# A change to a kernel

A Trainium2 kernel in Tile for eight cores. Each change is traced through the code before it is run; then its result is given, and at the end why.

## The inputs

From the reference program:

~~~python
D_MODEL = 1024
BATCH = 1
SEQ = 256
DEPTH = 1
HEAD_DIM = 64
N_HEADS_MOBA = 8
N_HEADS_SB = 8
MOBA_WIDTH = N_HEADS_MOBA * HEAD_DIM
SB_WIDTH = N_HEADS_SB * HEAD_DIM
N_BRANCHES = 2
IN_WIDTH = 3 * MOBA_WIDTH + 3 * SB_WIDTH + N_BRANCHES * D_MODEL
MOBA_BLOCK = 256
MOBA_TOPK = 3
MOBA_Q_CHUNK = 16
SB_Q_BLOCK = 128
D_FF = 2816
CONV_WIDTH = 3
REL_BUCKETS = 32
REL_MAX_DIST = 128
NORM_EPS = 1e-6
NEG_INF = -1e30
kernel_name = 'hybrid_moba_stickbreaking_convffn_block'
_drawn_inputs = setup_float32
def setup_float32(seed: int = 0) -> dict:
    key = jax.random.key(0)
    ks = jax.random.split(key, 16)
    f32 = jnp.float32
    nrm = lambda k, shp, sc: jax.random.normal(k, shp, f32) * sc
    return {
        'x': nrm(ks[0], (BATCH, SEQ, D_MODEL), 1.0),
        'c': nrm(ks[1], (BATCH, D_MODEL), 1.0),
        'w_ada': nrm(ks[2], (DEPTH, D_MODEL, 6 * D_MODEL), D_MODEL ** -0.5),
        'b_ada': nrm(ks[3], (DEPTH, 6 * D_MODEL), 0.02),
        'g_mix': 1.0 + nrm(ks[4], (DEPTH, D_MODEL), 0.05),
        'w_in': nrm(ks[5], (DEPTH, D_MODEL, IN_WIDTH), D_MODEL ** -0.5),
        'w_br_moba': nrm(ks[6], (DEPTH, MOBA_WIDTH, D_MODEL), MOBA_WIDTH ** -0.5),
        'w_br_sb': nrm(ks[7], (DEPTH, SB_WIDTH, D_MODEL), SB_WIDTH ** -0.5),
        'w_out': nrm(ks[8], (DEPTH, D_MODEL, D_MODEL), D_MODEL ** -0.5),
        'rel_bias': nrm(ks[9], (N_HEADS_MOBA, REL_BUCKETS), 0.5),
        'g_ffn': 1.0 + nrm(ks[10], (DEPTH, D_MODEL), 0.05),
        'w_up': nrm(ks[11], (DEPTH, D_MODEL, 2 * D_FF), D_MODEL ** -0.5),
        'w_conv': nrm(ks[12], (DEPTH, CONV_WIDTH, 2 * D_FF), CONV_WIDTH ** -0.5),
        'b_conv': nrm(ks[13], (DEPTH, 2 * D_FF), 0.02),
        'w_down': nrm(ks[14], (DEPTH, D_FF, D_MODEL), D_FF ** -0.5),
        'g_final': 1.0 + nrm(ks[15], (D_MODEL,), 0.05),
    }
def setup_float32(seed=0):
    import zlib
    import numpy as np
    out = dict(_drawn_inputs(seed))
    spreads = {}
    factors = {'b_conv': 4.883}
    for name, (base, spread) in spreads.items():
        noise = np.random.default_rng([zlib.crc32(name.encode()), seed]).standard_normal(out[name].shape)
        drawn = base * np.exp(spread * noise) if base else spread * noise
        out[name] = __import__('jax').numpy.asarray(drawn.astype(out[name].dtype))
    for name, factor in factors.items():
        out[name] = (out[name] * factor).astype(out[name].dtype)
    return out
def setup_inputs():
    return {k: jnp.asarray(v).astype(jnp.bfloat16) for k, v in setup_float32(0).items()}
~~~

## The kernel

This version passes the check below. Lines that stand in the diff are not repeated here, as marked.

~~~python
import math
import ml_dtypes
import numpy as np
import concourse.bass as bass
# ... lines 5 to 16 stand in the diff
        "c": (None, ALL),
        "w_ada": (None, ALL, None),
        "w_br_moba": (None, None, ALL),
        "w_br_sb": (None, None, ALL),
        "w_out": (None, None, ALL),
        "rel_bias": (ALL, None),
        "w_down": (None, ALL, None),
    }
def _bucket(n):
    n = np.maximum(np.asarray(n), 0)
    nf = np.maximum(n, 16).astype(np.float32)
    large = 16 + (np.log(nf / np.float32(16)) / math.log(8.0) * 16).astype(np.int32)
    return np.where(n < 16, n, np.minimum(large, 31))
def _hot():
    hot = np.zeros((33, 384))
    n = 255 - np.arange(384)
    b = _bucket(n)
    for bb in range(32):
# ... lines 35 to 56 stand in the diff
        return psp.tile([128, 512 if dt == F32 else 1024], dt, name=name, tag="ps")
    def after(inst, on):
        tc.add_manual_dep(
            inst.ins,
            on.ins.name,
            mybir.DependencyInfo(mybir.DependencyClass.Sync, mybir.DependencyReason.DATA),
            reason="pace",
        )
    mod1_all = S("mod1_all", [128, 8, 16], F32)
    mod2_all = S("mod2_all", [128, 8, 32], F32)
    oa_all = S("oa_all", [128, 4, 256])
    ob_all = S("ob_all", [128, 4, 256])
# ... lines 69 to 76 stand in the diff
    xt = S("xt", [128, 2, 1024])
    wq = S("wq", [128, 8, 6, 64])
    wg = S("wg", [128, 8, 2, 128])
    wbr = S("wbr", [128, 2, 4, 128])
# ... lines 81 to 142 stand in the diff
        ts(ce[:], ce[:], 1.0, None, ALU.add)
# ... lines 144 to 186 stand in the diff
                in_=win[:, bass.ds(pid * 128 + 3072 + j * 1024, 128)].rearrange("(k p) c -> p k c", p=128),
# ... lines 188 to 237 stand in the diff
                    vp[:, t * 128 : (t + 1) * 128],
                    hT[:, k, t * 128 : (t + 1) * 128],
                    wq[:, k, 4:6, :],
                    start=k == 0,
# ... lines 242 to 248 stand in the diff
        nc.vector.tensor_reduce(nm[:, 0:1], sp[:, 0:128], axis=AX.X, op=ALU.max, negate=True)
# ... lines 250 to 387 stand in the diff
            w = W3[i]
            u = P("up")
            for k in range(8):
                mm(u[0:w, 0:258], wu[:, k, g, i * 128 : i * 128 + w], h2[:, k, :], start=k == 0, stop=k == 7)
            return u
        def post(i, g, u):
            w = W3[i]
            zr = S(f"zr{i}{g}", [128, 258])
            tt(zr[0:w], u[0:w, 0:258], rs2[0:w], ALU.mult)
            bb = S(f"bb{i}{g}", [128, 1], F32)
            nc.gpsimd.tensor_scalar(
# ... lines 399 to 476 stand in the diff
~~~

## The check

Each version is built for the chip and then run in the instruction-level simulator with its race detector on. The run must end, and the outputs must be finite and agree with the reference within bounds. A version can fail by a data race, a semaphore race, a deadlock, NaN or inf, wrong values, a read of memory that it has not written, or a refusal by the build. The simulator fills memory that was never written with NaN and refuses most reads of bytes that still belong to an earlier tile. Tile gives a tile its slot at its first write; tiles of one tag take their slots in the order in which the code first writes them, while other ready work may be reordered; a deadlock over slots is found when the kernel is built.

## Change 1, to the kernel above

~~~diff
--- before.py
+++ after.py
@@ -5,12 +5,14 @@
 from concourse import mybir
 BF = mybir.dt.bfloat16
 F32 = mybir.dt.float32
+F32R = mybir.dt.float32r
 AF = mybir.ActivationFunctionType
 ALU = mybir.AluOpType
 AX = mybir.AxisListType
 ALL = ("core_a", "core_b", "hbm")
 EPS = 1e-6
 NEG = -1e30
+NSEM = 13
 LNEXP = "natural_log_exp_and_others"
 def input_shard_spec():
     return {
@@ -35,22 +37,45 @@
         hot[bb] = (b == bb) & (n >= 0)
     hot[32] = np.where(n < 0, NEG, 0.0)
     return hot.astype(ml_dtypes.bfloat16)
+def _sel():
+    base = np.zeros((128, 64))
+    for p in range(128):
+        base[p, 16 + p % 16] = 1.0
+    return base
+def _consts():
+    c = np.zeros((128, 64 + 128))
+    c[:, 0:64] = _sel()
+    c[:, 64:192] = (np.arange(128)[:, None] % 32) == (np.arange(128)[None, :] % 32)
+    return c.astype(ml_dtypes.bfloat16)
+def _bias_rows():
+    k = np.zeros((49, 48))
+    k[:48, :48] = np.eye(48) * 0.125
+    k[48, 8:16] = 0.125
+    k[48, 32:40] = 0.125
+    return k.astype(ml_dtypes.bfloat16)
 def kernel(tc, ins, outs):
     nc = tc.nc
-    hot_d = nc.inline_tensor(_hot(), name="khot")
-    eye8 = nc.inline_tensor(np.eye(8).astype(ml_dtypes.bfloat16), name="keye8")
+    consts = dict(
+        hot=nc.inline_tensor(_hot(), name="khot"),
+        eye8=nc.inline_tensor(np.eye(8).astype(ml_dtypes.bfloat16), name="keye8"),
+        sel=nc.inline_tensor(_consts(), name="ksel"),
+        brow=nc.inline_tensor(_bias_rows(), name="kbrow"),
+    )
     with (
         tc.sbuf_pool(name="sb", bufs=1) as sb,
-        tc.psum_pool(name="ps", bufs=8) as psp,
+        tc.psum_pool(name="ps", bufs=7) as psp,
+        tc.psum_pool(name="pw", bufs=1) as pwp,
         tc.manual_schedule(),
     ):
-        _body(tc, nc, ins, outs[0], sb, psp, hot_d, eye8)
-def _body(tc, nc, ins, out, sb, psp, hot_d, eye8):
+        _body(tc, nc, ins, outs[0], sb, psp, pwp, consts)
+def _body(tc, nc, ins, out, sb, psp, pwp, consts):
     mm = nc.tensor.matmul
     act = nc.scalar.activation
     ts = nc.vector.tensor_scalar
     tt = nc.vector.tensor_tensor
     stt = nc.vector.scalar_tensor_tensor
+    copy = nc.vector.tensor_copy
+    kw = dict(skip_group_check=True)
     def S(name, shape, dt=BF):
         return sb.tile(shape, dt, name=name)
     def P(name, dt=F32):
@@ -69,8 +94,8 @@
     m_all = S("m_all", [128, 8, 256])
     x1_all = S("x1_all", [128, 8, 256])
     ss_all = S("ss_all", [8, 256], F32)
-    y_all = S("y_all", [128, 8, 256])
-    f_all = S("f_all", [128, 8, 260])
+    y_all = S("y_all", [128, 2, 1024])
+    f_all = S("f_all", [128, 8, 256])
     ct = S("ct", [128, 1])
     hot = S("hot", [33, 384])
     wada = S("wada", [128, 6144])
@@ -81,62 +106,79 @@
     wo = S("wo", [128, 8, 128])
     wu = S("wu", [128, 8, 2, 352])
     wd = S("wd", [128, 3, 1024])
-    misc = S("misc", [72, 128])
+    bada = S("bada", [49, 128])
+    gm2 = S("gm2", [16, 128])
+    brow = S("brow", [49, 48])
     cw = S("cw", [8, 352])
     oh = S("oh", [128, 8])
     xo = S("xo", [128, 2, 128])
     rel = S("rel", [33, 1])
     hank = S("hank", [128, 256])
+    selt = S("selt", [128, 192])
+    gfin = S("gfin", [128, 256])
+    x1o = S("x1o", [128, 8, 32])
     x = ins["x"][0]
     win = ins["w_in"][0]
     wup = ins["w_up"][0]
     dma = nc.sync.dma_start
+    junkw = S("junkw", [128, 512])
+    nc.vector.memset(junkw[:], 0.0)
+    warm_ps = pwp.tile([128, 512], F32, name="warm", tag="pw")
+    def warm(n, c=512):
+        for _ in range(n):
+            mm(warm_ps[:, 0:c], junkw[:, 0:128], junkw[:, 0:c], start=True, stop=True)
+    nc.vector.memset(bada[:], 1.0)
     dma(out=ct[:], in_=ins["c"][0].rearrange("(p o) -> p o", o=1))
+    nc.scalar.dma_start(out=brow[:], in_=consts["brow"][:])
+    for t in range(2):
+        dma(out=wada[:, t * 1024 : (t + 1) * 1024], in_=ins["w_ada"][0][:, t * 1024 : (t + 1) * 1024])
+    nc.scalar.dma_start(out=bada[0:48, :], in_=ins["b_ada"][0].rearrange("(a b) -> a b", b=128))
     for t in range(2):
         dma(out=xt[:, t, :], in_=x[t * 128 : (t + 1) * 128, :])
-    for t in range(2):
-        dma(out=wada[:, t * 1024 : (t + 1) * 1024], in_=ins["w_ada"][0][:, t * 1024 : (t + 1) * 1024])
     pid = nc.sync.partition_id()
-    nc.gpsimd.dma_start(out=misc[0:48, :], in_=ins["b_ada"][0].rearrange("(a b) -> a b", b=128))
-    nc.gpsimd.dma_start(out=misc[48:56, :], in_=ins["g_mix"][0].rearrange("(a b) -> a b", b=128))
-    nc.gpsimd.dma_start(out=misc[56:64, :], in_=ins["g_ffn"][0].rearrange("(a b) -> a b", b=128))
-    nc.gpsimd.dma_start(out=misc[64:72, :], in_=ins["g_final"][:].rearrange("(a b) -> a b", b=128))
     nc.scalar.preload_act_table_set(LNEXP)
     ident_t = S("ident", [128, 128])
     ident = ident_t[:]
     anti = S("anti", [128, 128])
-    cum_f = S("cum_f", [128, 128], F32)
+    cum_f = S("cum_f", [128, 128], F32R)
+    cum_t = S("cum_t", [128, 128], F32)
     negm = S("negm", [128, 128])
     def tri(dst, fillin, op, fill, base, cm, step):
         nc.gpsimd.memset(dst[:], fillin)
         nc.gpsimd.affine_select(
             dst[:], dst[:], pattern=[[step, 128]], compare_op=op, fill=fill, base=base, channel_multiplier=cm
         )
+    nc.gpsimd.dma_start(out=gm2[0:8, :], in_=ins["g_mix"][0].rearrange("(a b) -> a b", b=128))
     tri(ident_t, 0.0, ALU.not_equal, 1.0, 0, 1, -1)
+    nc.gpsimd.dma_start(out=gm2[8:16, :], in_=ins["g_ffn"][0].rearrange("(a b) -> a b", b=128))
     nc.gpsimd.dma_start(out=rel[0:32, :], in_=ins["rel_bias"][0].rearrange("(p o) -> p o", o=1))
-    nc.gpsimd.dma_start(out=hot[:], in_=hot_d[:])
+    nc.gpsimd.dma_start(out=hot[:], in_=consts["hot"][:])
     epst = S("epst", [128, 1], F32)
     nc.vector.memset(epst[:], EPS)
     nc.vector.memset(rel[32:33, :], 1.0)
-    negones_f = S("negones_f", [128, 128], F32)
-    nc.vector.memset(negones_f[:], -1.0)
     ones_f = S("ones_f", [8, 128], F32)
     nc.vector.memset(ones_f[:], 1.0)
     ones_b = S("ones_b", [128, 128])
     nc.vector.memset(ones_b[:], 1.0)
     rs2 = S("rs2", [128, 258], F32)
     nc.vector.memset(rs2[:, 0:2], 1.0)
+    gmul = S("gmul", [128, 48], F32)
+    nc.vector.memset(gmul[:], 1.0)
+    neg_t = S("neg_t", [128, 128], F32)
+    nc.vector.memset(neg_t[:], -1.0)
+    negones = S("negones", [128, 128], F32R)
+    copy(negones[:], neg_t[:])
     with tc.collective(
         replica_groups=[list(range(8))],
         shared_outs=[t[:] for t in (mod1_all, mod2_all, oa_all, ob_all, m_all, x1_all, ss_all, y_all, f_all)],
-        sems=9,
+        sems=NSEM,
     ) as cc:
-        def bcast(k, dst, src, pat, **kw):
-            cc.remote_dma_broadcast_einops(dst, src, remote_sem=cc.sems[k], **kw, **pat)
+        def bcast(k, dst, src, **pat):
+            cc.remote_dma_broadcast_einops(dst, src, remote_sem=cc.sems[k], **pat)
             cc.wait_inc(cc.sems[k], 16, acquire=[dst])
             return cc.last_trigger
         tri(anti, 0.0, ALU.not_equal, 1.0, -127, 1, 1)
-        tri(cum_f, -1.0, ALU.is_ge, 0.0, 0, 1, -1)
+        tri(cum_t, -1.0, ALU.is_ge, 0.0, 0, 1, -1)
         tri(negm, NEG, ALU.is_ge, 0.0, 0, 1, -1)
         ce = S("ce", [128, 1], F32)
         act(ce[:], ct[:], AF.Exp, scale=-1.0)
@@ -144,43 +186,32 @@
         nc.vector.reciprocal(ce[:], ce[:])
         cact = S("cact", [128, 1])
         tt(cact[:], ct[:], ce[:], ALU.mult)
-        mp = P("miscT", BF)
-        nc.tensor.transpose(mp[:, 0:72], misc[:], ident[0:72, 0:72])
-        mcol = S("mcol", [128, 72], F32)
-        b8 = S("b8", [128, 48], F32)
-        junk = S("junk", [128, 1024])
-        junk2 = S("junk2", [128, 1024])
-        ss = S("ss", [128, 2], F32)
-        rs = S("rs", [128, 2], F32)
-        xn = S("xn", [128, 2, 1024])
-        act(junk[:], xt[:, 0, :], AF.Square, accum_out=ss[:, 0:1])
-        stt(junk2[:], xt[:, 1, :], 1.0, xt[:, 1, :], ALU.mult, ALU.mult, accum_out=ss[:, 1:2])
-        nc.vector.tensor_copy(mcol[:], mp[:, 0:72])
-        ts(b8[:], mcol[:, 0:48], 0.125, None, ALU.mult)
-        ts(b8[:, 8:16], mcol[:, 8:16], 1.0, 0.125, ALU.add, ALU.mult)
-        ts(b8[:, 32:40], mcol[:, 32:40], 1.0, 0.125, ALU.add, ALU.mult)
-        act(rs[:, 0:1], ss[:, 0:1], AF.Ln, scale=1.0 / 1024, bias=epst[:])
-        act(rs[:, 0:1], rs[:, 0:1], AF.Exp, scale=-0.5)
-        act(xn[:, 0, :], xt[:, 0, :], AF.Copy, scale=rs[:, 0:1])
-        act(rs[:, 1:2], ss[:, 1:2], AF.Ln, scale=1.0 / 1024, bias=epst[:])
-        act(rs[:, 1:2], rs[:, 1:2], AF.Exp, scale=-0.5)
-        ts(xn[:, 1, :], xt[:, 1, :], rs[:, 1:2], None, ALU.mult)
+        warm(9)
+        gp1 = P("gmT", BF)
+        nc.tensor.transpose(gp1[:, 0:16], gm2[:], ident[0:16, 0:16])
+        copy(gmul[:, 8:16], gp1[:, 0:8])
+        copy(gmul[:, 32:40], gp1[:, 8:16])
         mod1 = S("mod1", [128, 16], F32)
         mv1 = P("mv1")
-        mv = None
+        mm(mv1[:, 0:16], bada[:], brow[:, 0:16], start=True, stop=False, **kw)
         for j in range(16):
-            mv_ = mm(mv1[:, j : j + 1], wada[:, j * 128 : (j + 1) * 128], cact[:], start=True, stop=True)
-            if j == 7:
-                mv = mv_
-        tt(mod1[:], mv1[:, 0:16], b8[:, 0:16], ALU.add)
-        tt(mod1[:, 8:16], mod1[:, 8:16], mcol[:, 48:56], ALU.mult)
-        bcast(0, mod1_all[:], mod1[:], dict(repeat="R p f -> S p R f"))
+            mm(mv1[:, j : j + 1], wada[:, j * 128 : (j + 1) * 128], cact[:], start=False, stop=True, **kw)
+        tmod = tt(mod1[:], mv1[:, 0:16], gmul[:, 0:16], ALU.mult)
+        bcast(0, mod1_all[:], mod1[:], repeat="R p f -> S p R f")
+        warm(2)
+        fp = P("fline")
+        mm(fp[0:1, 0:384], rel[:], hot[:], start=True, stop=True)
+        fl = S("fl", [1, 384])
+        copy(fl[:], fp[0:1, 0:384])
+        fline = nc.dram_tensor("fline_d", [1, 384], BF)
+        nc.gpsimd.dma_start(out=fline[:, :], in_=fl[:])
+        nc.gpsimd.dma_start(out=hank[:], in_=bass.AP(tensor=fline, offset=0, ap=[[1, 128], [1, 256]]))
         src = win[:, 0:3072].rearrange("(k p) (g j c) -> p k g j c", p=128, g=2, j=3)
         for j in range(3):
             for g in range(2):
                 i = dma(out=wq[:, :, 2 * j + g, :], in_=src[:, :, g, j, bass.ds(pid * 64, 64)])
                 if j == 1 and g == 0:
-                    after(i, mv)
+                    after(i, tmod)
         for j in range(2):
             dma(
                 out=wg[:, :, j, :],
@@ -188,50 +219,65 @@
             )
         dma(out=wbr[:, 0], in_=ins["w_br_moba"][0].rearrange("(p j) c -> p j c", j=4))
         dma(out=wbr[:, 1], in_=ins["w_br_sb"][0].rearrange("(p j) c -> p j c", j=4))
+        for a, b in ((2048, 4096), (4096, 6144)):
+            dma(out=wada[:, a:b], in_=ins["w_ada"][0][:, a:b])
+        dma(out=oh[:], in_=consts["eye8"][bass.ds(pid, 1), :].broadcast_to([128, 8]))
         dma(out=xo[:], in_=x[:, bass.ds(pid * 128, 128)].rearrange("(t p) d -> p t d", p=128))
-        dma(out=oh[:], in_=eye8[bass.ds(pid, 1), :].broadcast_to([128, 8]))
-        xnT = S("xnT", [128, 8, 2, 128])
+        dma(
+            out=cw[0:6, :],
+            in_=ins["w_conv"][0].rearrange("t (g c) -> t g c", g=2)[:, :, bass.ds(pid * 352, 352)],
+        )
+        dma(out=cw[6:8, :], in_=ins["b_conv"][0].rearrange("(g c) -> g c", g=2)[:, bass.ds(pid * 352, 352)])
+        junk = S("junk", [128, 1024])
+        ss = S("ss", [128, 2, 2], F32)
+        rs = S("rs", [128, 2], F32)
+        dgx = S("dgx", [128, 2, 128])
+        xtp = [P("xtp") for _ in range(4)]
         for t in range(2):
-            pt = P("xtp", BF)
+            act(junk[:, 0:512], xt[:, t, 0:512], AF.Square, accum_out=ss[:, t, 0:1])
+            stt(junk[:, 512:1024], xt[:, t, 512:1024], 1.0, xt[:, t, 512:1024], ALU.mult, ALU.mult, accum_out=ss[:, t, 1:2])
+            tt(rs[:, t : t + 1], ss[:, t, 0:1], ss[:, t, 1:2], ALU.add)
+            act(rs[:, t : t + 1], rs[:, t : t + 1], AF.Ln, scale=1.0 / 1024, bias=epst[:])
+            act(rs[:, t : t + 1], rs[:, t : t + 1], AF.Exp, scale=-0.5)
+            ts(dgx[:, t, :], ident, rs[:, t : t + 1], None, ALU.mult)
             for k in range(8):
-                nc.tensor.transpose(pt[:, k * 128 : (k + 1) * 128], xn[:, t, k * 128 : (k + 1) * 128], ident)
-            pv = pt[:].rearrange("p (k s) -> p k s", k=8)
-            nc.vector.tensor_copy(xnT[:, 0:5, t, :], pv[:, 0:5])
-            nc.scalar.copy(xnT[:, 5:8, t, :], pv[:, 5:8])
-        fp = P("fline")
-        mm(fp[0:1, 0:384], rel[:], hot[:], start=True, stop=True)
-        fl = S("fl", [1, 384])
-        nc.scalar.copy(fl[:], fp[0:1, 0:384])
-        fline = nc.dram_tensor("fline_d", [1, 384], BF)
-        nc.gpsimd.dma_start(out=fline[:, :], in_=fl[:])
-        nc.gpsimd.dma_start(out=hank[:], in_=bass.AP(tensor=fline, offset=0, ap=[[1, 128], [1, 256]]))
+                mm(
+                    xtp[k // 2][:, (k % 2) * 256 + t * 128 : (k % 2) * 256 + t * 128 + 128],
+                    xt[:, t, k * 128 : (k + 1) * 128],
+                    dgx[:, t, :],
+                    start=t == 0 and k % 2 == 0,
+                    stop=True,
+                    **kw,
+                )
+        copy(cum_f[:], cum_t[:])
         ms1 = S("ms1", [128, 16], F32)
         nc.vector.tensor_reduce(ms1[:], mod1_all[:].rearrange("p r f -> p f r"), axis=AX.X, op=ALU.add)
         hT = S("hT", [128, 8, 256])
-        for k in range(8):
-            xin = xnT[:, k].rearrange("p t s -> p (t s)")
-            g, b = ms1[:, 8 + k : 9 + k], ms1[:, k : k + 1]
-            if k in (2, 5, 7):
-                act(hT[:, k, :], xin, AF.Identity, scale=g, bias=b)
-            else:
-                ts(hT[:, k, :], xin, g, b, ALU.mult, ALU.add)
+        for t in range(2):
+            for k in range(8):
+                xin = xtp[k // 2][:, (k % 2) * 256 + t * 128 : (k % 2) * 256 + t * 128 + 128]
+                g, b = ms1[:, 8 + k : 9 + k], ms1[:, k : k + 1]
+                dst = hT[:, k, t * 128 : (t + 1) * 128]
+                if k in (1, 4, 6):
+                    act(dst, xin, AF.Identity, scale=g, bias=b)
+                else:
+                    ts(dst, xin, g, b, ALU.mult, ALU.add)
         qp, kp, vp = P("qp"), P("kp"), P("vp")
         for k in range(8):
             mm(qp[:, 0:256], wq[:, k, 0:2, :], hT[:, k, :], start=k == 0, stop=k == 7)
             mm(kp[:, 0:256], wq[:, k, 2:4, :], hT[:, k, :], start=k == 0, stop=k == 7)
         qT, kT, vv = S("qT", [128, 256]), S("kT", [128, 256]), S("vv", [128, 2, 128])
         nc.scalar.mul(qT[:], qp[:, 0:256], 0.125)
-        nc.vector.tensor_copy(kT[:], kp[:, 0:256])
+        copy(kT[:], kp[:, 0:256])
         zp, sp = P("zp"), P("sp")
-        kw = dict(skip_group_check=True)
-        mm(zp[:, 0:256], kT[64:128, 0:128], qT[64:128, 0:256], start=True, stop=False, **kw)
-        mm(zp[:, 256:384], kT[64:128, 128:256], qT[64:128, 128:256], start=False, stop=False, **kw)
-        mm(zp[:, 0:128], ident, negm[:], start=False, stop=True, **kw)
-        mm(zp[:, 256:384], ident, negm[:], start=False, stop=True, **kw)
-        mm(sp[:, 0:128], qT[0:64, 0:128], kT[0:64, 0:128], start=True, stop=False, **kw)
-        mm(sp[:, 128:384], qT[0:64, 128:256], kT[0:64, 0:256], start=False, stop=False, **kw)
-        mm(sp[:, 0:128], anti[:], hank[:, 128:256], start=False, stop=True, **kw)
-        mm(sp[:, 128:384], anti[:], hank[:, 0:256], start=False, stop=True, **kw)
+        mm(zp[:, 0:128], ident, negm[:], start=True, stop=False, **kw)
+        mm(zp[:, 256:384], ident, negm[:], start=False, stop=False, **kw)
+        mm(sp[:, 0:128], anti[:], hank[:, 128:256], start=True, stop=False, **kw)
+        mm(sp[:, 128:384], anti[:], hank[:, 0:256], start=False, stop=False, **kw)
+        mm(zp[:, 0:256], kT[64:128, 0:128], qT[64:128, 0:256], start=False, stop=True, **kw)
+        mm(zp[:, 256:384], kT[64:128, 128:256], qT[64:128, 128:256], start=False, stop=True, **kw)
+        mm(sp[:, 0:128], qT[0:64, 0:128], kT[0:64, 0:128], start=False, stop=True, **kw)
+        mm(sp[:, 128:384], qT[0:64, 128:256], kT[0:64, 0:256], start=False, stop=True, **kw)
         for t in range(2):
             for k in range(8):
                 mm(
@@ -242,7 +288,7 @@
                     stop=k == 7,
                 )
         za = S("za", [128, 384], F32)
-        spf = S("spf", [128, 384], F32)
+        spf = S("spf", [128, 384], F32R)
         ts(za[:], zp[:, 0:384], 30.0, None, ALU.min)
         act(za[:], za[:], AF.Exp)
         nm = S("nm", [128, 2], F32)
@@ -250,138 +296,153 @@
         nc.vector.tensor_reduce(nm[:, 1:2], sp[:, 128:384], axis=AX.X, op=ALU.max, negate=True)
         act(za[:], za[:], AF.Ln, bias=1.0)
         stt(spf[:], zp[:, 0:384], 0.0, za[:], ALU.add, ALU.max)
-        mm(zp[:, 0:256], cum_f[:], spf[:, 0:256], start=False, stop=True, **kw)
-        mm(zp[:, 128:256], negones_f[:], spf[:, 256:384], start=False, stop=True, **kw)
-        mm(zp[:, 256:384], cum_f[:], spf[:, 256:384], start=False, stop=True, **kw)
         pe = S("pe", [128, 384], F32)
         psm = S("psm", [128, 2], F32)
         pb = S("pb", [128, 384])
         act(pe[:, 0:128], sp[:, 0:128], AF.Exp, bias=nm[:, 0:1], accum_out=psm[:, 0:1])
         act(pe[:, 128:384], sp[:, 128:384], AF.Exp, bias=nm[:, 1:2], accum_out=psm[:, 1:2])
-        nc.vector.tensor_copy(vv[:].rearrange("p t c -> p (t c)"), vp[:, 0:256])
+        gp = P("gp")
+        for k in range(8):
+            mm(gp[:, 0:256], wg[:, k, 0, :], hT[:, k, :], start=k == 0, stop=k == 7)
+        mm(zp[:, 0:256], cum_f[:], spf[:, 0:256], start=False, stop=True, **kw)
+        mm(zp[:, 128:256], negones[:], spf[:, 256:384], start=False, stop=True, **kw)
+        mm(zp[:, 256:384], cum_f[:], spf[:, 256:384], start=False, stop=True, **kw)
+        copy(vv[:].rearrange("p t c -> p (t c)"), vp[:, 0:256])
         nc.vector.reciprocal(psm[:], psm[:])
         ts(pb[:, 0:128], pe[:, 0:128], psm[:, 0:1], None, ALU.mult)
         ts(pb[:, 128:384], pe[:, 128:384], psm[:, 1:2], None, ALU.mult)
+        aT = S("aT", [128, 384])
+        act(aT[:], zp[:, 0:384], AF.Exp)
         ptp = P("ptp", BF)
         for j in range(3):
             nc.tensor.transpose(ptp[:, j * 128 : (j + 1) * 128], pb[:, j * 128 : (j + 1) * 128], ident)
         pT = S("pT", [128, 384])
-        nc.vector.tensor_copy(pT[:], ptp[:, 0:384])
-        aT = S("aT", [128, 384])
-        act(aT[:], zp[:, 0:384], AF.Exp)
+        copy(pT[:], ptp[:, 0:384])
         oT = S("oT", [128, 256])
         opa, opb = P("opa"), P("opb")
+        mm(opb[64:128, 0:256], vv[:, 0, 64:128], aT[:, 0:256], start=True, stop=False, **kw)
+        mm(opb[64:128, 128:256], vv[:, 1, 64:128], aT[:, 256:384], start=False, stop=True, **kw)
         mm(opa[0:64, 0:256], vv[:, 0, 0:64], pT[:, 0:256], start=True, stop=False, **kw)
         mm(opa[0:64, 128:256], vv[:, 1, 0:64], pT[:, 256:384], start=False, stop=True, **kw)
-        nc.vector.tensor_copy(oT[0:64], opa[0:64, 0:256])
+        nc.scalar.copy(oT[64:128], opb[64:128, 0:256])
+        copy(oT[0:64], opa[0:64, 0:256])
         pat_o = dict(repeat="R (a b) f -> S (R a) b f", sizes=dict(b=4))
-        bcast(1, oa_all[:], oT[0:64], pat_o)
-        mm(opb[64:128, 0:256], vv[:, 0, 64:128], aT[:, 0:256], start=True, stop=False, **kw)
-        mm(opb[64:128, 128:256], vv[:, 1, 64:128], aT[:, 256:384], start=False, stop=True, **kw)
-        nc.vector.tensor_copy(oT[64:128], opb[64:128, 0:256])
-        snd_o = bcast(2, ob_all[:], oT[64:128], pat_o)
-        gp = P("gp")
-        for j in range(2):
-            for k in range(8):
-                mm(gp[:, j * 256 : (j + 1) * 256], wg[:, k, j, :], hT[:, k, :], start=k == 0, stop=k == 7)
+        bcast(1, ob_all[:], oT[64:128], **pat_o)
+        snd_o = bcast(2, oa_all[:], oT[0:64], **pat_o)
+        for k in range(8):
+            mm(gp[:, 256:512], wg[:, k, 1, :], hT[:, k, :], start=k == 0, stop=k == 7)
         nc.scalar.preload_act_table_set("sigmoid_and_others")
         ge = S("ge", [128, 512], F32)
         act(ge[:], gp[:], AF.Sigmoid)
         nc.scalar.preload_act_table_set(LNEXP)
+        mod2 = S("mod2", [128, 32], F32)
+        mv2 = P("mv2")
+        mm(mv2[:, 0:32], bada[:], brow[:, 16:48], start=True, stop=False, **kw)
+        for j in range(32):
+            mm(mv2[:, j : j + 1], wada[:, (16 + j) * 128 : (17 + j) * 128], cact[:], start=False, stop=True, **kw)
+        tt(mod2[:], mv2[:, 0:32], gmul[:, 16:48], ALU.mult)
+        bcast(4, mod2_all[:], mod2[:], repeat="R p f -> S p R f")
         i = dma(out=wo[:], in_=ins["w_out"][0].rearrange("(p j) c -> p j c", j=8))
         after(i, snd_o)
-        for a, b in ((2048, 4096), (4096, 6144)):
-            dma(out=wada[:, a:b], in_=ins["w_ada"][0][:, a:b])
-        dma(
-            out=cw[0:6, :],
-            in_=ins["w_conv"][0].rearrange("t (g c) -> t g c", g=2)[:, :, bass.ds(pid * 352, 352)],
-        )
-        dma(out=cw[6:8, :], in_=ins["b_conv"][0].rearrange("(g c) -> g c", g=2)[:, bass.ds(pid * 352, 352)])
+        def load_wu(j, kh):
+            return dma(
+                out=wu[:, kh * 4 : kh * 4 + 4, j, :],
+                in_=wup[kh * 512 : (kh + 1) * 512, bass.ds(pid * 352 + j * 2816, 352)].rearrange(
+                    "(k p) c -> p k c", p=128
+                ),
+            )
+        load_wu(1, 0)
         xop = P("xop", BF)
         for t in range(2):
             nc.tensor.transpose(xop[:, t * 128 : (t + 1) * 128], xo[:, t, :], ident)
         xoT = S("xoT", [128, 256], F32)
-        nc.vector.tensor_copy(xoT[:], xop[:, 0:256])
+        copy(xoT[:], xop[:, 0:256])
         yap, ybp = P("yap"), P("ybp")
         for j in range(4):
+            mm(ybp[:, 0:256], wbr[:, 1, j, :], ob_all[:, j, :], start=j == 0, stop=j == 3)
+        for j in range(4):
             mm(yap[:, 0:256], wbr[:, 0, j, :], oa_all[:, j, :], start=j == 0, stop=j == 3)
-        for j in range(4):
-            mm(ybp[:, 0:256], wbr[:, 1, j, :], ob_all[:, j, :], start=j == 0, stop=j == 3)
         ta = S("ta", [128, 256], F32)
         tb = S("tb", [128, 256], F32)
         mT = S("mT", [128, 256])
-        tt(ta[:], yap[:, 0:256], ge[:, 0:256], ALU.mult)
         tt(tb[:], ybp[:, 0:256], ge[:, 256:512], ALU.mult)
-        tt(mT[:], ta[:], tb[:], ALU.add)
-        snd_m = bcast(3, m_all[:], mT[:], dict(repeat="R (a b) f -> S (R a) b f", sizes=dict(b=8)))
-        mod2 = S("mod2", [128, 32], F32)
-        mv2 = P("mv2")
-        for j in range(32):
-            mm(mv2[:, j : j + 1], wada[:, (16 + j) * 128 : (17 + j) * 128], cact[:], start=True, stop=True)
-        tt(mod2[:], mv2[:, 0:32], b8[:, 16:48], ALU.add)
-        tt(mod2[:, 16:24], mod2[:, 16:24], mcol[:, 56:64], ALU.mult)
-        bcast(4, mod2_all[:], mod2[:], dict(repeat="R p f -> S p R f"))
-        for j in (1, 0):
-            for kh in range(2):
-                i = dma(
-                    out=wu[:, kh * 4 : kh * 4 + 4, j, :],
-                    in_=wup[kh * 512 : (kh + 1) * 512, bass.ds(pid * 352 + j * 2816, 352)].rearrange(
-                        "(k p) c -> p k c", p=128
-                    ),
-                )
-                if j == 1 and kh == 0:
-                    after(i, snd_m)
-        dma(out=wd[:, 0:2, :], in_=ins["w_down"][0][0:256].rearrange("(k p) c -> p k c", p=128))
-        dma(out=wd[0:96, 2, :], in_=ins["w_down"][0][256:352])
+        snd_m = None
+        for h in range(2):
+            hs = slice(h * 128, h * 128 + 128)
+            tt(ta[:, hs], yap[:, hs], ge[:, hs], ALU.mult)
+            tt(mT[:, hs], ta[:, hs], tb[:, hs], ALU.add)
+            snd_m = bcast(3 + 2 * h, m_all[:, :, hs], mT[:, hs], repeat="R (a b) f -> S (R a) b f", sizes=dict(b=8))
+        i = load_wu(1, 1)
+        after(i, snd_m)
+        load_wu(0, 0)
+        warm(4)
         ms2 = S("ms2", [128, 32], F32)
         nc.vector.tensor_reduce(ms2[:], mod2_all[:].rearrange("p r f -> p f r"), axis=AX.X, op=ALU.add)
-        own = S("own", [128, 3], F32)
-        ot = S("ot", [128, 3, 8], F32)
-        tt(ot[:, 0, :], ms2[:, 0:8], oh[:], ALU.mult)
-        tt(ot[:, 1, :], ms2[:, 24:32], oh[:], ALU.mult)
-        tt(ot[:, 2, :], mcol[:, 64:72], oh[:], ALU.mult)
+        own = S("own", [128, 1], F32)
+        ot = S("ot", [128, 8], F32)
+        tt(ot[:], ms2[:, 0:8], oh[:], ALU.mult)
         nc.vector.tensor_reduce(own[:], ot[:], axis=AX.X, op=ALU.add)
+        gtb = S("gtb", [128, 8, 128])
+        copy(gtb[:], ms2[:, 24:32].unsqueeze(2).to_broadcast([128, 8, 128]))
+        cwp = P("cwp", BF)
+        for i, w in enumerate((128, 128, 96)):
+            nc.tensor.transpose(cwp[0:w, i * 8 : i * 8 + 8], cw[:, i * 128 : i * 128 + w], ident[0:8, 0:8])
+        gtp = [P("gtp") for _ in range(2)]
+        gtr = S("gtr", [128, 1024])
+        for d in range(8):
+            mm(gtp[d // 4][:, (d % 4) * 128 : (d % 4) * 128 + 128], gtb[:, d, :], ident, start=True, stop=True)
+        for h in range(2):
+            nc.scalar.copy(gtr[:, h * 512 : (h + 1) * 512], gtp[h][:])
+        ccol = S("ccol", [128, 3, 8], F32)
+        nc.vector.memset(ccol[:, 2, :], 0.0)
+        copy(ccol[:, 0:2, :].rearrange("p a b -> p (a b)"), cwp[:, 0:16])
+        copy(ccol[0:96, 2, :], cwp[0:96, 16:24])
+        x1b = S("x1b", [128, 256])
+        sq = S("sq", [128, 256])
         mxp = P("mxp")
-        for k in range(8):
-            mm(mxp[:, 0:256], wo[:, k, :], m_all[:, k, :], start=k == 0, stop=k == 7)
-        x1 = S("x1", [128, 256], F32)
-        x1b = S("x1b", [128, 256])
-        stt(x1b[:], mxp[:, 0:256], own[:, 0:1], xoT[:], ALU.mult, ALU.add)
-        bcast(5, x1_all[:], x1b[:], dict(repeat="R p f -> S p R f"))
-        sq = S("sq", [128, 256])
+        for h in range(2):
+            hs = slice(h * 128, h * 128 + 128)
+            for k in range(8):
+                mm(mxp[:, hs], wo[:, k, :], m_all[:, k, hs], start=k == 0, stop=k == 7)
+            stt(x1b[:, hs], mxp[:, hs], own[:, 0:1], xoT[:, hs], ALU.mult, ALU.add)
+            snd_x = bcast(6 + h, x1_all[:, :, hs], x1b[:, hs], repeat="R p f -> S p R f")
         tt(sq[:], x1b[:], x1b[:], ALU.mult)
         sqp = P("sqp")
         mm(sqp[0:1, 0:256], ones_b[:, 0:1], sq[:], start=True, stop=True)
         ssr = S("ssr", [1, 256], F32)
         nc.scalar.copy(ssr[:], sqp[0:1, 0:256])
-        bcast(6, ss_all[:], ssr[:], dict(repeat="R p f -> S (R p) f"))
-        stt(x1[:], mxp[:, 0:256], own[:, 0:1], xoT[:], ALU.mult, ALU.add)
-        cwp = P("cwp", BF)
-        for i, w in enumerate((128, 128, 96)):
-            nc.tensor.transpose(cwp[0:w, i * 8 : i * 8 + 8], cw[:, i * 128 : i * 128 + w], ident[0:8, 0:8])
-        ccol = S("ccol", [128, 3, 8], F32)
-        nc.vector.tensor_copy(ccol[:, 0:2, :].rearrange("p a b -> p (a b)"), cwp[:, 0:16])
-        nc.vector.memset(ccol[:, 2, :], 0.0)
-        nc.vector.tensor_copy(ccol[0:96, 2, :], cwp[0:96, 16:24])
+        bcast(8, ss_all[:], ssr[:], repeat="R p f -> S (R p) f")
+        warm(6)
+        i = load_wu(0, 1)
+        after(i, snd_x)
+        dma(out=wd[:, 0:2, :], in_=ins["w_down"][0][0:256].rearrange("(k p) c -> p k c", p=128))
+        dma(out=wd[0:96, 2, :], in_=ins["w_down"][0][256:352])
+        nc.gpsimd.dma_start(out=selt[:], in_=consts["sel"][:])
+        nc.gpsimd.dma_start(
+            out=gfin[:],
+            in_=bass.AP(tensor=ins["g_final"], offset=0, ap=[[256, 4], [0, 32], [1, 256]]),
+        )
         wsum = S("wsum", [128, 3, 2], F32)
         tt(wsum[:], ccol[:, :, 0:2], ccol[:, :, 2:4], ALU.add)
         tt(wsum[:], wsum[:], ccol[:, :, 4:6], ALU.add)
         ts(wsum[:], wsum[:], -1.0, None, ALU.mult)
-        gdiag = S("gdiag", [128, 128])
-        ts(gdiag[:], ident, own[:, 2:3], None, ALU.mult)
         dg = S("dg", [128, 3, 3, 128])
         for i in range(3):
             for t in range(3):
-                nc.vector.tensor_scalar(dg[:, i, t, :], ident, ccol[:, i, 2 * t + 1 : 2 * t + 2], None, ALU.mult)
+                ts(dg[:, i, t, :], ident, ccol[:, i, 2 * t + 1 : 2 * t + 2], None, ALU.mult)
+        dv = S("dv", [128, 3, 128])
+        for t in range(3):
+            ts(dv[:, t, :], ident, ccol[:, 2, 2 * t : 2 * t + 1], None, ALU.mult)
         h2 = S("h2", [128, 8, 258])
-        ts(h2[:, :, 0:1].rearrange("p k o -> p (k o)"), ms2[:, 8:16], -1.0, None, ALU.mult)
-        ts(h2[:, :, 1:2].rearrange("p k o -> p (k o)"), ms2[:, 8:16], -1.0, None, ALU.mult)
-        for k in range(8):
-            g = ms2[:, 16 + k : 17 + k]
-            if k in (2, 5):
-                act(h2[:, k, 2:258], x1_all[:, k, :], AF.Copy, scale=g)
-            else:
-                ts(h2[:, k, 2:258], x1_all[:, k, :], g, None, ALU.mult)
+        grep = S("grep", [128, 8, 128])
+        copy(grep[:], ms2[:, 16:24].unsqueeze(2).to_broadcast([128, 8, 128]))
+        for o in range(2):
+            ts(h2[:, :, o : o + 1].rearrange("p k o -> p (k o)"), ms2[:, 8:16], -1.0, None, ALU.mult)
+        tt(h2[:, :, 2:130], x1_all[:, :, 0:128], grep[:], ALU.mult)
+        tt(h2[:, 0:5, 130:258], x1_all[:, 0:5, 128:256], grep[:, 0:5], ALU.mult)
+        for k in range(5, 8):
+            act(h2[:, k, 130:258], x1_all[:, k, 128:256], AF.Copy, scale=ms2[:, 16 + k : 17 + k])
+        dma(out=x1o[:], in_=x1_all[:, :, bass.ds(pid * 32, 32)])
         W3 = (128, 128, 96)
         ff = S("ff", [128, 3, 256])
         def up_mm(i, g):
@@ -399,78 +460,131 @@
                 bb[0:w], zr[0:w, 0:1], wsum[0:w, i, g : g + 1], ccol[0:w, i, 6 + g : 7 + g], ALU.mult, ALU.add
             )
             return zr, bb
+        def conv(dst, i, taps, z):
+            w = W3[i]
+            for t in range(3):
+                mm(dst[0:w, 0:256], taps[0:w, t, 0:w], z[0:w, t : t + 256], start=t == 0, stop=t == 2)
+        wdg = S("wdg", [128, 3, 1024])
         sqa = P("sqa")
-        gls = []
-        for i in range(3):
+        gl = [S(f"gl{i}", [128, 256]) for i in range(3)]
+        ug0 = up_mm(0, 1)
+        mm(sqa[:, 0:256], ones_f[:], ss_all[:], start=True, stop=True)
+        act(rs2[:, 2:258], sqa[:, 0:256], AF.Ln, scale=1.0 / 1024, bias=epst[:])
+        act(rs2[:, 2:258], rs2[:, 2:258], AF.Exp, scale=-0.5)
+        nc.scalar.preload_act_table_set("gelu_apprx_tanh_and_others")
+        uv0 = up_mm(0, 0)
+        zg, bg = post(0, 1, ug0)
+        zv, bv = post(0, 0, uv0)
+        ug1 = up_mm(1, 1)
+        cp = P("cp")
+        conv(cp, 0, dg[:, 0], zg)
+        def val_taps(i, zv):
             w = W3[i]
-            ug = up_mm(i, 1)
-            if i == 0:
-                mm(sqa[:, 0:256], ones_f[:], ss_all[:], start=True, stop=True)
-                act(rs2[:, 2:258], sqa[:, 0:256], AF.Ln, scale=1.0 / 1024, bias=epst[:])
-                act(rs2[:, 2:258], rs2[:, 2:258], AF.Exp, scale=-0.5)
-                nc.scalar.preload_act_table_set("gelu_apprx_tanh_and_others")
-            zg, bg = post(i, 1, ug)
-            uv = up_mm(i, 0)
-            cp = P("cp")
-            for t in range(3):
-                mm(cp[0:w, 0:256], dg[0:w, i, t, 0:w], zg[0:w, t : t + 256], start=t == 0, stop=t == 2)
-            zv, bv = post(i, 0, uv)
             tv = S(f"tv{i}", [128, 256], F32)
             act(tv[0:w], zv[0:w, 2:258], AF.Copy, scale=ccol[0:w, i, 4:5])
             stt(tv[0:w], zv[0:w, 1:257], ccol[0:w, i, 2:3], tv[0:w], ALU.mult, ALU.add)
             stt(tv[0:w], zv[0:w, 0:256], ccol[0:w, i, 0:1], tv[0:w], ALU.mult, ALU.add)
-            gl = S(f"gl{i}", [128, 256])
-            act(gl[0:w], cp[0:w, 0:256], AF.Gelu_apprx_tanh, bias=bg[0:w])
-            stt(ff[0:w, i, :], tv[0:w], bv[0:w], gl[0:w], ALU.add, ALU.mult)
-        nc.scalar.preload_act_table_set(LNEXP)
-        yp = S("yp", [128, 8, 256])
-        dps = [P("dp") for _ in range(4)]
-        for i, w in enumerate(W3):
-            for d in range(8):
-                mm(
-                    dps[d // 2][:, (d % 2) * 256 : (d % 2) * 256 + 256],
-                    wd[0:w, i, d * 128 : (d + 1) * 128],
-                    ff[0:w, i, :],
-                    start=i == 0 and d % 2 == 0,
-                    stop=i == 2,
-                    skip_group_check=True,
-                )
-        for dd in range(4):
-            dst = yp[:, dd * 2 : dd * 2 + 2, :].rearrange("p k s -> p (k s)")
-            if dd % 2:
-                nc.vector.tensor_copy(dst, dps[dd][:])
-            else:
-                nc.scalar.copy(dst, dps[dd][:])
-        bcast(7, y_all[:], yp[:], dict(rearrange="R p S f -> S p R f"))
-        yr = P("yr")
-        for r in range(8):
-            mm(yr[:, 0:256], ident, y_all[:, r, :], start=r == 0, stop=r == 7)
-        x2 = S("x2", [128, 256])
-        stt(x2[:], yr[:, 0:256], own[:, 1:2], x1[:], ALU.mult, ALU.add)
-        sq2 = S("sq2", [128, 256])
-        tt(sq2[:], x2[:], x2[:], ALU.mult)
-        fo = S("fo", [128, 260])
-        ftp = P("ftp")
-        for t in range(2):
-            mm(ftp[:, t * 128 : (t + 1) * 128], x2[:, t * 128 : (t + 1) * 128], gdiag[:], start=True, stop=True)
-        for t in range(2):
-            mm(ftp[:, 256 + t : 257 + t], sq2[:, t * 128 : (t + 1) * 128], ones_b[:, 0:1], start=True, stop=True)
-        nc.vector.tensor_copy(fo[:, 256:258], ftp[:, 256:258])
-        tt(fo[:, 258:260], ftp[:, 256:258], fo[:, 256:258], ALU.subtract)
-        nc.scalar.copy(fo[:, 0:256], ftp[:, 0:256])
-        bcast(8, f_all[:], fo[:], dict(repeat="R p f -> S p R f"))
-        fs = S("fs", [128, 2], F32)
-        stat = f_all[:, :, 256:260].rearrange("p r (h t) -> p t r h", t=2)
-        nc.vector.tensor_reduce(fs[:], stat, axis=AX.XY, op=ALU.add)
-        act(fs[:], fs[:], AF.Ln, scale=1.0 / 1024, bias=epst[:])
-        act(fs[:], fs[:], AF.Exp, scale=-0.5)
-        res = S("res", [128, 2, 1024])
-        for t in range(2):
-            ts(
-                res[:, t, :].rearrange("p (r d) -> p r d", r=8),
-                f_all[:, :, t * 128 : (t + 1) * 128],
-                fs[:, t : t + 1],
-                None,
+            return tv
+        def glu(i, v, bv, cpg, bg):
+            w = W3[i]
+            act(gl[i][0:w], cpg[0:w, 0:256], AF.Gelu_apprx_tanh, bias=bg[0:w])
+            perm = dict(s=8, t=2)
+            stt(
+                ff[0:w, i, :].rearrange("p (t s q) -> p s t q", **perm),
+                v[0:w, 0:256].rearrange("p (s t q) -> p s t q", **perm),
+                bv[0:w],
+                gl[i][0:w].rearrange("p (s t q) -> p s t q", **perm),
+                ALU.add,
                 ALU.mult,
             )
-            dma(out=out[0, t * 128 : (t + 1) * 128, :], in_=res[:, t, :])
+        tv = val_taps(0, zv)
+        uv1 = up_mm(1, 0)
+        zg1, bg1 = post(1, 1, ug1)
+        glu(0, tv, bv, cp, bg)
+        zv1, bv1 = post(1, 0, uv1)
+        ug2 = up_mm(2, 1)
+        cp1 = P("cp")
+        conv(cp1, 1, dg[:, 1], zg1)
+        tv1 = val_taps(1, zv1)
+        uv2 = up_mm(2, 0)
+        zg2, bg2 = post(2, 1, ug2)
+        glu(1, tv1, bv1, cp1, bg1)
+        zv2, bv2 = post(2, 0, uv2)
+        cp2, cv2 = P("cp"), P("cv")
+        for i, w in enumerate(W3):
+            nc.gpsimd.tensor_tensor(wdg[0:w, i, :], wd[0:w, i, :], gtr[0:w, :], ALU.mult)
+        yp = S("yp", [128, 2, 1024])
+        dps = [P("dp") for _ in range(4)]
+        def down(i):
+            w = W3[i]
+            for dh in range(2):
+                for t in range(2):
+                    mm(
+                        dps[2 * dh + t][:],
+                        ff[0:w, i, t * 128 : (t + 1) * 128],
+                        wdg[0:w, i, dh * 512 : (dh + 1) * 512],
+                        start=i == 0,
+                        stop=i == 2,
+                        **kw,
+                    )
+        down(0)
+        conv(cp2, 2, dg[:, 2], zg2)
+        conv(cv2, 2, dv[:], zv2)
+        down(1)
+        glu(2, cv2, bv2, cp2, bg2)
+        nc.scalar.preload_act_table_set(LNEXP)
+        down(2)
+        for dh in range(2):
+            ds = slice(dh * 512, (dh + 1) * 512)
+            nc.scalar.copy(yp[:, 0, ds], dps[2 * dh][:])
+            copy(yp[:, 1, ds], dps[2 * dh + 1][:])
+            bcast(9 + dh, y_all[:, :, ds], yp[:, :, ds], rearrange="R (S q) t d -> S (R q) t d")
+        yr = P("yr")
+        for d in range(8):
+            po = (d // 2) * 32
+            mm(
+                yr[po : po + 32, (d % 2) * 128 : (d % 2) * 128 + 128],
+                x1o[:, d, :],
+                ident,
+                start=d % 2 == 0,
+                stop=False,
+                tile_position=(0, po),
+                **kw,
+            )
+        warm(5)
+        for dq in range(4):
+            po = dq * 32
+            for t in range(2):
+                mm(
+                    yr[po : po + 32, 0:256],
+                    selt[:, 16 - 16 * t : 48 - 16 * t],
+                    y_all[:, t, dq * 256 : (dq + 1) * 256],
+                    start=False,
+                    stop=t == 1,
+                    tile_position=(0, po),
+                    **kw,
+                )
+        st2 = S("st2", [128, 1], F32)
+        st2b = S("st2b", [128, 2])
+        sqj = S("sqj", [128, 256])
+        yg = S("yg", [128, 256], F32)
+        act(sqj[:], yr[:, 0:256], AF.Square, accum_out=st2[:])
+        tt(yg[:], yr[:, 0:256], gfin[:], ALU.mult)
+        copy(st2b[:, 0:1], st2[:])
+        tt(st2b[:, 1:2], st2[:], st2b[:, 0:1], ALU.subtract)
+        stp = P("stp")
+        for h in range(2):
+            mm(stp[:, 0:1], selt[:, 64:192], st2b[:, h : h + 1], start=h == 0, stop=h == 1)
+        fs = S("fs", [128, 1], F32)
+        act(fs[:], stp[:, 0:1], AF.Ln, scale=1.0 / 1024, bias=epst[:])
+        act(fs[:], fs[:], AF.Exp, scale=-0.5)
+        res = S("res", [128, 256])
+        ts(res[:], yg[:], fs[:], None, ALU.mult)
+        for h in range(2):
+            hp = slice(64 * h, 64 * h + 64)
+            bcast(11 + h, f_all[hp], res[hp], repeat="R p f -> S p R f")
+            for dq in (2 * h, 2 * h + 1):
+                dma(
+                    out=out[0, :, dq * 256 : (dq + 1) * 256].rearrange("(r s) f -> s r f", r=8),
+                    in_=f_all[dq * 32 : dq * 32 + 32],
+                )
~~~

### Trace

1. The diff, hunk by hunk.
 - Head: `F32R`, `NSEM = 13`, constants `_consts` ([128,192]) and `_bias_rows` ([49,48]). Tag "ps" goes from 8 to 7 slots; a pool "pw" takes one.
 - Tiles: `y_all` becomes [128,2,1024] and `f_all` [128,8,256]. `misc` is split into `bada`, `gm2`, `gfin`; `brow`, `selt`, `x1o`, `junkw` are new.
 - Modulation: bias through a matmul, gain through `gmul`.
 - x transpose: matmul against `dgx` into four `xtp` banks.
 - Attention: masks go first in `zp`/`sp`; float32r prefix sums.
 - Sends: m, x1, y and the result are each sent in halves, on semaphores 0 to 12.
 - FFN and tail: hand-pipelined up/conv, gate folded into `wdg`, token-major down product, a 32-token shard per core, new final norm.

2. Modulation. `mm(mv1[:, 0:16], bada[:], brow[:, 0:16], start=True, stop=False` has K=49. Who writes row 48 of `bada`? `nc.vector.memset(bada[:], 1.0)` does, and the DMA then covers only rows 0:48. Column f becomes 0.125·b_ada[f·128+p], plus 0.125 for f=8..15. The sixteen products have `start=False`, so they add. Multiplying by `gmul` (1 in 0:8, g_mix in 8:16) gives an eighth of the shift and (1+scale)·g; the reduction over eight ranks restores it. For mod2, `brow[:, 16:48]` puts the one at global 32:40, which matches `copy(gmul[:, 32:40], gp1[:, 8:16])`. Values agree.

3. x transpose. For t=0, k=0, start clears the bank and writes 0:128. k=1 writes 256:384 with start false; its bits are clear, so it overwrites. For t=1, k=0 and k=1 write 128:256 and 384:512, again on clear bits. For k=7 the bank is `xtp[3]`, columns 256 and up, which k=6 cleared. Element [d,s] is x[s,d]·rs[s]. The Trainium skill's PSUM page states this idiom: first_mm only on the first matmul in the bank, disjoint columns afterwards.

4. Masks first. `zp[:, 0:128]` starts; 256:384 overwrites. Then `zp[:, 0:256]` with start false meets set bits in 0:128 and clear bits in 128:256. Does one instruction do both? The bits act per column on the written quadrants, so 0:128 adds and 128:256 overwrites. 256:384 adds. Masked entries stay near -1e30: `min`, Exp, Ln give 0, and `ALU.max` against 0 gives `spf`=0. No inf arises. For `sp`, both hank products cover 0:384 first, and both score products add.

5. float32r. `cum_f`, `negones` and `spf` are all F32R, each written by a VectorE instruction (`copy`, `copy`, `stt`) from F32 sources. The memset and select act on `cum_t` and `neg_t`, which are F32. Operands match on both sides of each matmul, and the output is fp32 PSUM. Rounding in the sum matters little where the exponent is strongly negative.

6. PSUM slots, seven for "ps". Can a first write need an eighth slot?
 - `gp1`, `mv1`, `fp` end before four `xtp`; then `qp`, `kp` make six at most.
 - At `gp`: `zp`, `sp`, `vp`, `gp`, four.
 - At `opa`: `gp`, `opb`, `opa`, three.
 - `cwp`, two `gtp`, `mxp`, `sqp`: at most five, with yap and ybp already consumed by the mT sends.
 - Up section: at first write of `cp`, ug1 plus cp, with `ug0`, `uv0`, `sqa` having all readers earlier. Later at most `cp1`, `ug2`, `uv2`.
 - `down(0)` opens four `dps`; `cp2` and `cv2` make six. They close in `glu(2...)`, which is before `down(2)`.
 - `yr` and `stp` come after the dps copies.
 Peak is six plus one warm bank. No cycle.

7. Semaphores. The indices used are 0; 1, 2; 4; 3, 5; 6, 7; 8; 9, 10; 11, 12. All thirteen are distinct and below `sems=NSEM`; each is waited for 16 once. No two transfers share one. All cores issue the same sequence, so no crossed order appears.

8. m and x1 halves. `mT[:, hs]` with b=8 gives a=16, destination partition R·16+a, as `wo` is laid out. The second half of `mxp` starts with start=True in the same bank: does this destroy half 0? Only bits are cleared, and half 0 is already complete; its data stays. The `stt` read and the PE write share a bank and are kept apart by the bank tracking.

9. Gate. `gtb[:, d, :]` repeats ms2[:,24+d] along the free axis; times ident it gives out[m,n]=gate[d·128+n] on every row. Four products with start=True in one bank accumulate nothing. `wdg` is built on GpSimd from SBUF operands only, so its lack of PSUM access does not matter; rows 0:96 only are used for i=2.

10. Up and conv. `h2` columns 0:2 come from the two `ts`, 2:130 from one `tt`, 130:258 from k=0..4 on VectorE and 5..7 on ScalarE: fully written. `dv[:, t]` uses `ccol[:, 2, 2t]`, the value tap of chunk 2, replacing the three vector steps. `conv(cv2, 2, dv[:], zv2)` reads rows 0:96 of `zv2`, which `post` wrote.

11. Token permutation. In `glu`, ff position t·128+s·16+q receives token s·32+t·16+q. The down product for t then has partition s·16+q. `"R (S q) t d -> S (R q) t d"` sends core S rows q from each R to partition R·16+q. With S=3, t=1, q=2 the token is 114, within 96..127. The rearranged output has three free dimensions (8,2,16); the inputs are contiguous runs. The Trainium skill describes three-dimensional patterns for such DVE layouts.

12. Final accumulation. `x1o` takes tokens pid·32..+32. For d=0, po=0, start clears quadrant 0 of the bank; d=1 writes 128:256 on clear bits; d=7 has po=96, columns 128:256. Does start at po=32 clear quadrant 0? The zero region is only the quadrants written, so no. Then `selt[:, 16:48]` maps q to row q for t=0, and `selt[:, 0:32]` maps q to 16+q for t=1; both match tok=t·16+q. These add over the x1 values. Column tiles are disjoint quadrants with K=128, so no row tiles conflict.

13. Norm and output. `selt[:, 64:192]` sums rows with equal p mod 32, thus four channel groups of one token; the hi/lo bf16 split preserves the sum. `gfin` row p holds channels (p//32)·256 onward through `[[256, 4], [0, 32], [1, 256]]`. Its three-dimensional source against a [128,256] destination has equal counts (32768); whether `ins["g_final"]` is a handle there is not shown. The earlier `ins["g_final"][:]` is consistent with a handle. Output `(r s)` with r=8 gives token r·32+s, matching `f_all[dq*32 : dq*32 + 32]`. Semaphores 11 and 12 acquire exactly the partition halves that the output DMAs read.

14. Forecast. No certain fault was met. The riskiest access is the mixed accumulation into `yr` over `x1o` and the redistributed `y_all`; `start=d % 2 == 0` per quadrant and the two `selt` windows close it. The residual risk is a builder refusal at the `gfin` source or the tiled matmul arguments. A pass is expected.

Verdict before the run: it passes the check (chance of passing: 80 in 100).

### Result

The version was refused by the build.

~~~text
AssertionError: scalar_tensor_tensor: out lowers to [[768, 128], [16, 8], [128, 2], [1, 16]], which has 3 free dimensions of more than one element; the compiler back end takes at most two besides the partition dimension (contiguous dimensions merge: slice or rearrange the operand so that they do, or issue one scalar_tensor_tensor per outer index) (the compiler back end: "ScalarTensorTensor instruction requires 2D or 3D inputs")
~~~

## Trying a fix

The refused instruction is the `stt` in `glu`, which change 1 rewrote. Its output `ff[0:w, i, :]` is viewed as `"p (t s q) -> p s t q"` with s=8, t=2, q=16. Chunks are 768 elements apart per partition (3·256), so the message's `[768, 128]` is the partition dimension; s steps 16, t steps 128 and q steps 1. No neighbouring pair merges in that order, leaving three free dimensions where two are allowed. Step 11 counted these three and wrongly accepted them. A repair that leaves the code behind `glu` as it is has to keep the token permutation that `yp` and `y_all` rely on. Fixing t leaves (s, q) with two dimensions on the inputs and one contiguous run on the output, and costs two instructions; fixing s would cost eight. The other printed `stt` calls have at most one free dimension.

~~~diff
--- before.py
+++ after.py
@@ -490,12 +490,13 @@
             act(gl[i][0:w], cpg[0:w, 0:256], AF.Gelu_apprx_tanh, bias=bg[0:w])
             perm = dict(s=8, t=2)
-            stt(
-                ff[0:w, i, :].rearrange("p (t s q) -> p s t q", **perm),
-                v[0:w, 0:256].rearrange("p (s t q) -> p s t q", **perm),
-                bv[0:w],
-                gl[i][0:w].rearrange("p (s t q) -> p s t q", **perm),
-                ALU.add,
-                ALU.mult,
-            )
+            for t in range(2):
+                stt(
+                    ff[0:w, i, t * 128 : (t + 1) * 128].rearrange("p (s q) -> p s q", s=8),
+                    v[0:w, 0:256].rearrange("p (s t q) -> p s t q", **perm)[:, :, t, :],
+                    bv[0:w],
+                    gl[i][0:w].rearrange("p (s t q) -> p s t q", **perm)[:, :, t, :],
+                    ALU.add,
+                    ALU.mult,
+                )
         tv = val_taps(0, zv)
         uv1 = up_mm(1, 0)
~~~

Each `stt` now sees inputs with s step 32 and q step 1, and an output of 128 contiguous elements, so the two-dimension limit holds. Output t·128+s·16+q still receives token s·32+t·16+q, and both halves together fill all 256 columns. No tile or slot is added. The open risk lies in lines the builder had not reached: the partition-splitting broadcast of `yp`, the matmuls with `tile_position`, and the final halves. A pass is likelier than not. Chance of passing: 81 in 100.

The patched version passed the check.

The run confirms that the split closes the refusal and that the lines behind it pass together; the patched version was not run on a chip. The patch cures the fault and keeps the change, at the cost of one more instruction per `glu` call. "Chunks are 768 elements apart per partition" is false: partitions are 768 apart in `ff`, chunks 256.

## Why change 1 failed

The deciding rule comes from the message: after contiguous dimensions merge, an operand of `scalar_tensor_tensor` may keep at most two free dimensions of more than one element. Before the change this `stt` wrote `ff[0:w, i, :]` plainly, from a plain `tv[0:w]` and `gl[0:w]`, so each operand had a single free dimension, which is within the limit.

On a chip. The build refuses this version, so no program exists and nothing reaches a chip.

The trace in hindsight. Step 11 went wrong. It had the right view and said "The rearranged output has three free dimensions (8,2,16)", then closed with "The Trainium skill describes three-dimensional patterns for such DVE layouts". That took a three-dimensional limit as three free dimensions, whereas the message's "2D or 3D inputs" leaves two besides the partition. Computing the steps from `perm` would have shown that nothing merges; the limit itself had to be known.

The token arithmetic in that step holds, including token 114, and the patched version relies on it unchanged.

Two smaller slips had no part in the refusal. Step 2 says that each core holds an eighth of the shift, but only the bias and the added one are eighths: `c` and `w_ada` are split over the cores, so each core adds its own partial product. Step 10 speaks of three vector steps, but the first step of `val_taps` is an `act` on ScalarE.

Steps 13 and 14 put the refusal risk on the `gfin` source and the tiled matmul arguments. The patched version keeps both and passes, so the builder accepts them. It also keeps the `x1o` accumulation of step 12, and its outputs agree with the reference within bounds.

To carry over. When a change folds a permutation into any operand of `scalar_tensor_tensor`, write out each operand's steps and counts, merge what is contiguous, and count the free dimensions left: more than two is refused.
